# A change to a kernel

A Trainium2 kernel in raw Bass. Each change is traced through the code before it is run; then its result is given, and at the end why.

## The inputs

From the reference program:

~~~python
D_MODEL = 1024
BATCH = 1
SEQ = 512
DEPTH = 2
N_MIXERS = 2
N_NSA_LAYERS = (DEPTH + 1) // 2
N_HGRN_LAYERS = DEPTH // 2
NSA_HEADS = 16
NSA_KV_GROUPS = 4
NSA_GROUP_SIZE = NSA_HEADS // NSA_KV_GROUPS
NSA_HEAD_DIM = D_MODEL // NSA_HEADS
NSA_Q_DIM = NSA_HEADS * NSA_HEAD_DIM
NSA_KV_DIM = NSA_KV_GROUPS * NSA_HEAD_DIM
NSA_IN_DIM = NSA_Q_DIM + 6 * NSA_KV_DIM + 3 * NSA_HEADS
CMP_BLOCK = 32
CMP_STRIDE = 16
SEL_BLOCK = 64
N_SELECT = 8
WINDOW = 512
Q_BLOCK = 32
FORCED_SCORE = 1.0e4
REL_BUCKETS = 32
REL_MAX_DISTANCE = 1024
HGRN_EXPAND = 128
HGRN_HEADS = D_MODEL // HGRN_EXPAND
HGRN_KEY_DIM = HGRN_EXPAND
HGRN_VALUE_DIM = D_MODEL // HGRN_HEADS
HGRN_F_DIM = HGRN_HEADS * HGRN_KEY_DIM
HGRN_IN_DIM = 2 * HGRN_F_DIM + 2 * D_MODEL
HGRN_CHUNK = 32
MOE_GROUPS = 4
MOE_EXPERTS_PER_GROUP = 4
MOE_EXPERTS = MOE_GROUPS * MOE_EXPERTS_PER_GROUP
MOE_TOP_K = 2
MOE_FF = 512
MOE_ROW_BLOCK = 128
NORM_EPS = 1e-6
HEAD_DIM = 64
D_FF = 2752
A_HEADS = 6
A_WIDTH = 384
def setup_inputs(seed=0):
    out = dict(first_inputs(seed))
    for name, value in second_inputs(seed + 1).items():
        if name != "x":
            out[name + "_2"] = value
    return out
def setup_inputs(seed=0):
    import zlib
    import numpy as np
    out = dict(_drawn_inputs(seed))
    spreads = {}
    factors = {'norm_g': 3.33,
     'nsa_q_gain': 8.0,
     'nsa_k_gain': 8.0,
     'nsa_cmp_pe': 6.578,
     'hgrn_lower_bounds': 7.655,
     'hgrn_out_gain': 6.9,
     'ffn1_norm_2': 3.292,
     'rwkv_a0_2': 2.866,
     'rwkv_k_k_2': 8.0,
     'rwkv_k_a_2': 4.81,
     'rwkv_ln_w_2': 5.805,
     'rwkv_ln_b_2': 8.0,
     'rwkv_vres_mu_2': 44.427,
     'rwkv_v0_2': 67.989,
     'dsa_kv_norm_2': 8.0,
     'ffn2_norm_2': 4.671,
     'final_norm_2': 22.117}
    for name, (base, spread) in spreads.items():
        noise = np.random.default_rng([zlib.crc32(name.encode()), seed]).standard_normal(out[name].shape)
        drawn = base * np.exp(spread * noise) if base else spread * noise
        out[name] = jnp.asarray(drawn.astype(out[name].dtype))
    for name, factor in factors.items():
        out[name] = (out[name] * factor).astype(out[name].dtype)
    return out
~~~

## The kernel

This version passes the check below. Parts that the changes do not touch are left out, as marked.

~~~python
from contextlib import ExitStack
from itertools import chain
import numpy as np
import concourse.bass as bass
from concourse import mybir
ALU = mybir.AluOpType
ACT = mybir.ActivationFunctionType
F32 = mybir.dt.float32
F32R = mybir.dt.float32r
I32 = mybir.dt.int32
AX = mybir.AxisListType.X
NEG = -1.0e30
BUCKET_STARTS = [0, 1, 2, 3, 4, 5, 6, 7, 8, 9, 10, 11, 12, 13, 14, 15, 16, 21, 27, 35, 46, 59, 77,
                 99, 128, 166, 216, 280, 363, 470]
NSLOT = 2
SLOT = 4096
# ... lines 17 to 21 left out
NG = NB - TAIL
# ... lines 23 to 45 left out
class Signal:
    def __init__(self, sem, step=1):
        self.sem, self.step, self.table = sem, step, {}
        self.begin(False)
    def begin(self, final):
        self.n, self.final = 0, final
    def mark(self, *key):
        self.n += self.step
        if key:
            self.table[key] = self.n
        return self.sem, self.step
    def also(self, *key):
        self.table[key] = self.n
    def at(self, *key):
        return self.sem, self.table[key] if self.final else 0
class Engine(Signal):
    def start(self, e):
        self.e, self.known = e, {}
    def wait_ge(self, sem, value):
        if value > self.known.get(id(sem), 0):
            self.known[id(sem)] = value
            self.e.wait_ge(sem, value)
    def chain(self):
        self.wait_ge(self.sem, self.n)
class Count:
# ... lines 71 to 74 left out
    reciprocal = tensor_tensor_scan = copy_predicated = max = match_replace = tensor_tensor_reduce = op
# ... lines 76 to 83 left out
    def take(self, key, *ends):
        i = self.n % len(self.bufs)
        self.n += 1
        self.place[key], self.before_it[key], self.ends[i] = i, self.ends[i], ends
        return self.bufs[i]
    def buf(self, key):
        return self.bufs[self.place.get(key, 0)]
    def before(self, key):
        return [signal.at(*event) for signal, *event in self.before_it[key]]
# ... lines 93 to 103 left out
def pipeline(n, *stages):
    for t in range(n + len(stages) - 1):
        for s, f in enumerate(stages):
            if f is not None and 0 <= t - s < n:
                f(t - s)
def steps(n, *stages):
    for t in range(n + len(stages) - 1):
        for s, f in enumerate(stages):
# ... lines 112 to 114 left out
def build(nc, T, out):
    ctx = ExitStack()
    with ctx:
        def sb(name, shape, dt=F32):
            return ctx.enter_context(nc.sbuf_tensor(name, shape, dt))
        def sem(name):
            return ctx.enter_context(nc.semaphore(name))
# ... lines 122 to 125 left out
        slot_bufs = [sb(f"slot{i}", [128, SLOT])[:, :] for i in range(NSLOT)]
        xT = sb("xT", [128, 8, 512])
        hflat, hflat_r = both("hT", 4096)
        hT, hTr = (x[:, :].rearrange("p (k t) -> p k t", k=8) for x in (hflat, hflat_r))
        wbuf, wbuf_r = both("wbuf", SLOT)
# ... lines 131 to 138 left out
        arena, arena_r = both("arena", ARENA)
        psum = [ctx.enter_context(nc.psum_tensor(f"ps{i}", [128, 512], F32)) for i in range(8)]
        rdram = nc.dram_tensor("rdram", (16, 640), F32).ap()
        skew = nc.dram_tensor("skew", (16, 128 * 641), F32).ap()
        hrow = nc.dram_tensor("hrow", (512, 1024), F32).ap()
        yrow = [nc.dram_tensor(f"yrow{i}", (NG * 128, 1024), F32).ap() for i in range(2)]
        pe, act, dve, pool = (Engine(sem(f"{n}_done")) for n in ("pe", "act", "dve", "pool"))
        sp = Engine(sem("sp_none"))
        weights_in = [Signal(sem(f"weights_in{i}"), 16) for i in range(NSLOT + 5)]
        consts_in, x_in, inputs_in = (Signal(sem(n), 16) for n in ("consts_in", "x_in", "inputs_in"))
# ... lines 149 to 154 stand in the diff
        combined = [Signal(sem(f"combined{i}"), 16) for i in range(8)]
# ... lines 156 to 162 stand in the diff
            rings.append(Ring(bufs))
            return rings[-1]
        slots = ring(list(zip(slot_bufs, weights_in)))
        def banks(*which):
            return ring([psum[i][:, :] for i in which])
        all_banks = banks(*range(8))
        class Banks:
            def __init__(self, stage):
                self.stage = stage
            def take(self, key, *ends):
                return all_banks.take((self.stage, key), *ends)
            def buf(self, key):
                return all_banks.buf((self.stage, key))
            def before(self, key):
                return all_banks.before((self.stage, key))
# ... lines 178 to 184 left out
        class Arena:
            def __init__(self, at=0, end=ARENA):
                self.at, self.end = at, end
            def r(self, *shape):
                self.at += -self.at % 64
                return self.f(*shape, of=arena_r)
            def f(self, *shape, of=arena):
                n = int(np.prod(shape))
                assert self.at + n <= self.end, (self.at, n, self.end)
                ap = of[:, self.at:self.at + n]
                self.at += n
                if len(shape) == 2:
                    ap = ap.rearrange("p (a b) -> p a b", a=shape[0])
                if len(shape) == 3:
                    ap = ap.rearrange("p (a b c) -> p a b c", a=shape[0], b=shape[1])
                return ap
        def sm(name, a=0, b=None):
            o, w = SOFF[name]
            return small[:, o + a:o + (w if b is None else b)]
# ... lines 204 to 206 left out
        ident, ones, blk = cn("ident"), cn("ones"), cn("blk")
        eps, geps, ceps, qeps = tiny[:, 0:1], tiny[:, 1:2], tiny[:, 2:3], tiny[:, 3:4]
# ... lines 209 to 222 left out
        def tiles_job(src, kt=8, n=4):
            return (src, n * kt * 128, [(j * kt * 128 + k * 128, min(4, kt - k) * 128) for j in range(n)
                                        for k in range(0, kt, 4)])
        def halves_job(src, order=(1, 0)):
# ... lines 227 to 229 left out
        def fetch(s, key, src, cols, *ends):
            buf, arrived = slots.take(key, *ends)
            for end in slots.before(key):
                sp.wait_ge(*end)
            s.dma_start(buf[:, 0:cols], src).then_inc(*arrived.mark(*key))
# ... lines 235 to 245 left out
        def cut_hi(a, c, i):
# ... lines 247 to 250 left out
            src, arrived = slots.buf((c.name, "job", j))
            act.wait_ge(*arrived.at(c.name, "job", j))
# ... lines 253 to 255 left out
            a.activation(hi[:, 0:w], src[:, off:off + w], ACT.Copy).then_inc(*act.mark(c.name, "hi", i))
        def cut_lo(v, c, i):
# ... lines 258 to 261 left out
            src, _ = slots.buf((c.name, "job", j))
# ... lines 263 to 266 left out
        def lin3_pe(p, c, ps, pieces, name, count, rh, rl, end, kt=8, ready=None, first=0, stacked=False):
# ... lines 268 to 309 left out
        def tok3_pe(p, c, ps, pieces, name, width, rh, rl, end, ready=None):
            bank = [ps.take((*name, t4), end(t4)) for t4 in range(4)]
            for t4 in range(4):
                for e in ps.before((*name, t4)):
                    pe.wait_ge(*e)
            for k in range(8):
                n = next(pieces)
                hi, lo = (x[:, 0:width] for x in pairs.buf((c.name, n)))
                pe.wait_ge(*dve.at(c.name, "lo", n))
                if ready is not None:
                    pe.wait_ge(*ready(k))
                hi_cols, lo_cols = (by_halves(x) if width == 512 else x for x in (hi, lo))
                for t4 in range(4):
                    o, cs = bank[t4][:, 0:width], slice(t4 * 128, t4 * 128 + 128)
                    p.matmul(o, rh[:, k, cs], hi_cols, start=k == 0, stop=False, skip_group_check=True)
                    p.matmul(o, rl[:, k, cs], hi_cols, start=False, stop=False, skip_group_check=True)
                    t = p.matmul(o, rh[:, k, cs], lo_cols, start=False, stop=k == 7, skip_group_check=True)
                t.then_inc(*pe.mark(c.name, "used", n))
            pe.also(*name)
# ... lines 329 to 343 left out
        def rms_act(a, name, ps, m, dst, bias=None, split=False):
# ... lines 345 to 359 left out
        def rms_dve(v, name, m, dst, gain, bias=None, lo=None):
# ... lines 361 to 451 left out
        def group_pe(p, key, ps, mat, sq):
            bank = ps.take((*key, "ssq"), (act, *key, "root"))
            for e in ps.before((*key, "ssq")):
                pe.wait_ge(*e)
            pe.wait_ge(*act.at(*key, "sq"))
            p.matmul(bank[:, 0:sq.shape[-1]], mat, sq, start=True, stop=True, skip_group_check=True) \
                .then_inc(*pe.mark(*key, "ssq"))
        def group_act(a, key, ps, src, sq, rs, n):
            a.activation(sq, src, ACT.Square).then_inc(*act.mark(*key, "sq"))
            act.wait_ge(*pe.at(*key, "ssq"))
            a.activation(rs, ps.buf((*key, "ssq"))[:, 0:sq.shape[-1]], ACT.Sqrt, scale=1.0 / n, bias=eps) \
                .then_inc(*act.mark(*key, "root"))
        def group_dve(v, key, dst, src, rs, gain):
            dve.wait_ge(*act.at(*key, "root"))
            v.reciprocal(rs, rs).then_inc(*dve.mark())
            dve.chain()
            if gain is None:
                v.tensor_tensor(dst, src, rs, ALU.mult).then_inc(*dve.mark(*key, "normed"))
            else:
                v.scalar_tensor_tensor(out=dst, in0=src, scalar=gain, in1=rs, op0=ALU.mult, op1=ALU.mult) \
                    .then_inc(*dve.mark(*key, "normed"))
# ... lines 473 to 481 left out
        def ada_pe(p, ps, groups):
            for group in groups:
# ... lines 484 to 487 left out
                for s, (j, sl) in enumerate(group):
                    src, arrived = slots.buf(("ada", j, sl)) if group in late else pre.slices[sl]
# ... lines 490 to 521 left out
        def ada_dve(v, ps, groups):
            for group in groups:
# ... lines 524 to 526 left out
                dve.wait_ge(*pe.at("ada col", j, at))
                v.tensor_tensor(modv[:, j, at * 4:at * 4 + 4 * n], ps.buf(("ada col", j, at))[:, 0:4 * n],
                                sm("ada_b", j * 24 + at * 4, j * 24 + at * 4 + 4 * n), ALU.add) \
                    .then_inc(*dve.mark("ada", j, at))
                if (j, 3) in group:
                    dve.chain()
                    v.scalar_tensor_tensor(out=Acol[:, j, :], in0=modv[:, j, 8:16], scalar=1.0,
                                           in1=sm("norm_g", 8 * j, 8 * j + 8), op0=ALU.add, op1=ALU.mult) \
                        .then_inc(*dve.mark("ada all", j))
                yield
        pre = Stage("pre")
        ar = Arena()
        Rb = ar.f(16, 512)
        pre.slices = [(arena[:, 4096 + i * SLOT:4096 + (i + 1) * SLOT], weights_in[NSLOT + i]) for i in range(4)]
        ar = Arena(20480)
        pre.sq, pre.rs, pre.tmp = [ar.f(512), ar.f(512)], ar.f(512), [ar.f(512), ar.f(512)]
        arow = arena[:, ARENA - 1152:ARENA - 640]
        pre.rrow, pre.OH, pre.tbl = ar.f(640), ar.f(640), ar.f(16)
        pre.z = arena[:, 0:4096].rearrange("p (k t) -> p k t", k=8)
        pre.ps = Banks("pre")
        pre.cuts = None
        def pre_sp(s, cuts):
            s.dma_start(small[:, 0:EARLY], T["small"][:, 0:EARLY]).then_inc(*consts_in.mark("all"))
            s.dma_start(const[:, :], T["const"]).then_inc(*consts_in.mark("all"))
            s.dma_start(xT[:, :, :], T["x"]).then_inc(*x_in.mark("all"))
            for j, sl in chain(*early):
                dst, arrived = pre.slices[sl]
                s.dma_start(dst, T["ada"][j * 6 + sl]).then_inc(*arrived.mark("ada", j, sl))
            fetch_job(s, cuts, 0)
            fetch_job(s, cuts, 1)
            for dst, src in ((small[:, EARLY:], T["small"][:, EARLY:]), (masks[:, :, :], T["masks"]),
                             (pre.OH[0:33, :], T["onehot"]), (pre.tbl[0:33, :], T["tbl"])):
                s.dma_start(dst, src).then_inc(*inputs_in.mark("all"))
        def pre_pe(p):
# ... lines 561 to 563 left out
            for k in range(8):
                pe.wait_ge(*act.at("pre", "sq", k))
                p.matmul(bank, ones, pre.sq[k % 2], start=k == 0, stop=k == 7, skip_group_check=True) \
                    .then_inc(*pe.mark("pre", "ssq", k))
# ... lines 568 to 571 left out
        def pre_row_pe(p):
            pe.wait_ge(*inputs_in.at("all"))
            for hf in range(2):
# ... lines 575 to 577 left out
                p.matmul(bank[0:16, 0:320], pre.tbl[0:33, :], pre.OH[0:33, hf * 320:hf * 320 + 320], start=True,
                         stop=True, skip_group_check=True).then_inc(*pe.mark("pre", "row", hf))
        def pre_act(a, cuts):
            act.wait_ge(*consts_in.at("all"))
            act.wait_ge(*dve.at("pre", "consts"))
            a.activation(cond, sm("c"), ACT.Silu).then_inc(*act.mark("cond"))
            act.wait_ge(*x_in.at("all"))
            for k in range(8):
                if k > 1:
                    act.wait_ge(*pe.at("pre", "ssq", k - 2))
                a.activation(pre.sq[k % 2], xT[:, k, :], ACT.Square).then_inc(*act.mark("pre", "sq", k))
            act.wait_ge(*pe.at("pre", "ssq", 7))
            a.activation(pre.rs, pre.ps.buf("ssq"), ACT.Sqrt, scale=1.0 / 1024, bias=eps).then_inc(*act.mark("pre", "root"))
# ... lines 591 to 594 left out
            act.wait_ge(*dve.at("ada all", 0))
            for k in range(8):
                act.wait_ge(*dve.at("pre", "z", k))
                a.activation(hTr[:, k, :], pre.z[:, k, :], ACT.Identity, scale=Acol[:, 0, k:k + 1], bias=modv[:, 0, k:k + 1]) \
                    .then_inc(*act.mark("pre", "h", k))
        def pre_dve(v, cuts, lo):
            v.memset(eps, 1e-6).then_inc(*dve.mark())
# ... lines 602 to 605 left out
            dve.wait_ge(*consts_in.at("all"))
            v.tensor_reduce(which, ident.rearrange("p (a s) -> p s a", a=4)[:, 0:6, :], AX, ALU.add).then_inc(*dve.mark())
# ... lines 608 to 611 left out
            v.reciprocal(pre.rs, pre.rs).then_inc(*dve.mark())
            dve.chain()
            for k in range(8):
                v.tensor_tensor(pre.z[:, k, :], xT[:, k, :], pre.rs, ALU.mult).then_inc(*dve.mark("pre", "z", k))
# ... lines 616 to 625 left out
            def low(k):
                dve.wait_ge(*act.at("pre", "h", k))
                dve.wait_ge(*dve.at("pre", "whole", k))
                v.tensor_tensor(lo[:, k, :], pre.tmp[k % 2], hTr[:, k, :].bitcast(F32), ALU.subtract) \
                    .then_inc(*dve.mark("pre", "lo", k))
            pipeline(8, whole, low)
        def pre_row_dve(v):
            for hf in range(2):
                dve.wait_ge(*pe.at("pre", "row", hf))
                v.tensor_copy(pre.rrow[0:16, hf * 320:hf * 320 + 320], pre.ps.buf(("row", hf))[0:16, 0:320]) \
                    .then_inc(*dve.mark("pre", "row", hf))
        nsa = Stage("nsa")
        ar = Arena()
        ar.at = 8192
        nsa.hl = Arena().r(8, 512)
        nsa.q = ar.f(8, 512)
        nsa.ks, nsa.kw = ar.f(2, 512), ar.f(2, 512)
        nsa.vt = ar.f(4, 512)
        nsa.gate = ar.f(4, 48)
        nsa.kcmp, nsa.vcmp = ar.f(2, 32), ar.f(2, 4, 64)
        nsa.hid = ar.f(4, 32)
        nsa.pev = ar.f(2)
        nsa.qr, nsa.qs, nsa.qneg = ar.f(8, 4, 2), ar.f(8, 4, 2), ar.f(8, 4, 2)
        mark = ar.at
# ... lines 650 to 655 stand in the diff
        def bias_skew(s, side):
            sp.wait_ge(*bias_row_out.at("all"))
            s.dma_start(bass.AP(skew.tensor, 8 * side * 82048, [[82048, 8], [641, 128], [1, 640]]),
                        bass.AP(rdram.tensor, 8 * side * 640, [[640, 8], [0, 128], [1, 640]])).then_inc(*skewed[side].mark("all"))
        def bias_load(s, side):
            sp.wait_ge(*skewed[side].at("all"))
            s.dma_start(Rb[:, 8 - 8 * side:16 - 8 * side, :],
                        bass.AP(skew.tensor, 8 * side * 82048 + 127, [[640, 128], [82048, 8], [1, 512]])) \
                .then_inc(*bias_in[side].mark("all"))
        def nsa_norm(i):
            dst = (nsa.ks if i < 2 else nsa.kw)[:, i % 2, :] if i < 4 else nsa.q[:, i - 4, :]
            return dst, sm("k_gain", 1, 2) if i < 2 else sm("k_gain", 2, 3) if i < 4 else sm("q_gain")
        def nsa_proj_sp(s):
            fetch_job(s, nsa.cuts, 2)
            sp.wait_ge(*dve.at("pre", "row", 1))
            s.dma_start(rdram, pre.rrow[0:16, :]).then_inc(*bias_row_out.mark("all"))
# ... lines 672 to 683 stand in the diff
            def q_sums(i):
                bank = nsa.ps.take(("q sums", i), (act, "nsa", "q root", i))
                for e in nsa.ps.before(("q sums", i)):
# ... lines 687 to 692 stand in the diff
            pre_row_pe(p)
            for i in range(12):
                lin3_pe(p, nsa.cuts, nsa.ps, pieces, ("nsa", "proj", i), 1, hTr, nsa.hl,
                        lambda _: (act, "nsa", "norm", i, "sq"))
                if 0 < i < 5:
# ... lines 698 to 705 stand in the diff
            pe.wait_ge(*act.at("nsa", "sigmoid"))
            for t4 in range(4):
# ... lines 708 to 748 stand in the diff
                cut_hi(a, c, 2 * i + 3)
                cut_hi(a, c, 2 * i + 4)
                act.wait_ge(*pe.at("nsa", "raw", i))
                a.activation(in_halves((nsa.kc if i < 2 else nsa.vc)[:, i % 2, :]), by_pairs(nsa.ps.buf(("nsa", "raw", i))),
                             ACT.Copy).then_inc(*act.mark("nsa", "raw", i))
            def squares(i):
                sq, bank = in_halves(nsa.raw[i % 2][0]), by_pairs(nsa.ps.buf(("nsa", "proj", i, 0)))
# ... lines 756 to 758 left out
                else:
                    a.activation(in_halves(nsa_norm(i)[0]), bank, ACT.Identity, scale=nsa_norm(i)[1]).then_inc(*act.mark())
                if i > 1:
                    act.wait_ge(*(pe.at("nsa", "norm", i - 2, "ssq") if i < 6 else pe.at("nsa", "q sums", i - 2)))
                a.activation(sq, bank, ACT.Square).then_inc(*act.mark("nsa", "norm", i, "sq"))
            def root(i):
                if i < 4:
                    rs = nsa.raw[i % 2][1]
                    if i > 1:
                        act.wait_ge(*dve.at("nsa", "norm", i - 2, "normed"))
                    act.wait_ge(*pe.at("nsa", "norm", i, "ssq"))
                    a.activation(rs, nsa.ps.buf(("nsa", "norm", i, "ssq")), ACT.Sqrt, scale=1.0 / 64, bias=eps) \
                        .then_inc(*act.mark("nsa", "norm", i, "root"))
                else:
                    act.wait_ge(*pe.at("nsa", "q sums", i))
                    a.activation(nsa.qr[:, i - 4].rearrange("p a b -> p (a b)"), nsa.ps.buf(("q sums", i))[:, 0:8], ACT.Sqrt,
                                 bias=qeps).then_inc(*act.mark("nsa", "q root", i))
            for i in range(12):
                cut_hi(a, c, 2 * i + 11)
# ... lines 778 to 810 stand in the diff
            for buf, of in ((nsa.kcf, "pe_k"), (nsa.vcf, "pe_v")):
                v.tensor_copy(buf[:, 1024:1056], sm(of)).then_inc(*dve.mark())
            v.memset(nsa.vcmp, 0.0).then_inc(*dve.mark("nsa", "vcmp zero"))
            for i in range(4):
                cut_lo(v, c, 2 * i + 3)
                cut_lo(v, c, 2 * i + 4)
            pre_row_dve(v)
            def norm(i):
                dst, gain = nsa_norm(i)
# ... lines 820 to 861 stand in the diff
        att.raw, att.cmp = wbuf[:, 2048:2304], wbuf[:, 3840:4096]
        att.rows = [by_branch(x) for x in (wbuf[:, 2304:2816], wbuf[:, 2816:3840], ar.f(1536), ar.f(2048))]
        att.turned = [ar.f(1536), ar.f(2048)]
        att.st = [ar.f(24) for _ in range(4)]
        att.rooted = [wbuf[:, i * 1024:i * 1024 + 1024].rearrange("p (a b) -> p a b", a=2) for i in range(2)]
        att.ps = banks(0, 1, 2, 3, 4, 5)
        att.ada = banks(6)
        att.out = banks(7)
        att.lo = arena_r[:, 8192:12288].rearrange("p (k t) -> p k t", k=8)
# ... lines 871 to 890 left out
        def att_pe(p):
            edge(pe, "att")
            extra = ada_pe(p, att.ada, late)
            def scores(u):
# ... lines 895 to 898 left out
                for b in (1, 2):
                    keys = nsa.ks if b == 1 else nsa.kw
                    for half, rows in enumerate(halves):
# ... lines 902 to 907 left out
                if qt == 0:
                    for t4 in range(4):
                        for half, rows in enumerate(halves):
                            t = p.matmul(att.ps.buf(("scores", u, 0, half))[:, 256 + t4 * 32:287 + t4 * 32],
                                         nsa.q[rows, tile, t4 * 128:t4 * 128 + 128], nsa.kcmp[rows, tile // 4, 0:31],
                                         start=True, stop=True, skip_group_check=True)
                    t.then_inc(*pe.mark("att", "scores", u, 2))
            def turn(u):
# ... lines 916 to 927 left out
                if qt == 0:
# ... lines 929 to 931 left out
                    pe.wait_ge(*dve.at("att", "scaled", u, "cmp"))
# ... lines 933 to 935 left out
                    t.then_inc(*pe.mark("att", "turned", u, "cmp"))
            def values(u):
# ... lines 938 to 943 left out
                if qt == 0:
                    pe.wait_ge(*act.at("att", "turned", u, "cmp"))
# ... lines 946 to 976 left out
        def att_act(a, cuts):
# ... lines 978 to 987 left out
            def cmp_exps(u):
                act.wait_ge(*dve.at("att", "top", u))
                a.activation(att.cmp, att.cmp, ACT.Exp).then_inc(*act.mark("att", "exp", u))
# ... lines 991 to 1044 left out
        def att_dve(v, cuts):
# ... lines 1046 to 1048 left out
            def bias(u, b):
# ... lines 1050 to 1066 left out
                dve.wait_ge(*bias_in[tile // 4].at("all"))
# ... lines 1068 to 1090 left out
            def scale(u):
# ... lines 1092 to 1147 left out
                pool.wait_ge(*bias_in[tile // 4].at("all"))
                pool.wait_ge(*act.at("nsa", "q root", tile + 4))
# ... lines 1150 to 1161 left out
        def res_pe(p, m, moe):
            pe.also("edge", m.name)
            pieces = iter(range(16))
# ... lines 1165 to 1264 left out
        def moe_sp(s, m):
# ... lines 1266 to 1271 left out
            def load(b, i):
                dst, arrived = m.w.take((b, i), (act, n, "hi", b, i, 3), (dve, n, "lo", b, i, 3))
# ... lines 1274 to 1276 left out
                src = T["moe"][which, i, :, :].rearrange("a p c -> (a p) c")
# ... lines 1278 to 1309 left out
        def moe_hi(a, m, piece):
            n, (b, part, j) = m.name, piece
            src, arrived = m.w.buf((b, part))
# ... lines 1313 to 1317 left out
        def moe_lo(v, m, piece):
            n, (b, part, j) = m.name, piece
            src, _ = m.w.buf((b, part))
# ... lines 1321 to 1549 left out
        def moe_act(a, m, norm=None, cuts=None):
# ... lines 1551 to 1567 left out
            for t4 in range(1, 4):
                for hf in range(2):
                    act.wait_ge(*pe.at(n, "row", t4, hf))
                    a.activation(m.rows[:, t4, hf * 512:hf * 512 + 512], m.rps.buf((t4, hf)), ACT.Copy,
                                 scale=m.rs[:, t4:t4 + 1]).then_inc(*act.mark(n, "row", t4, hf))
# ... lines 1573 to 1608 left out
            def y_hi(b):
# ... lines 1610 to 1612 left out
                for hf in range(2):
                    a.activation(m.yh[b - NG][:, hf * 512:hf * 512 + 512], ps.buf(("y", b, hf)), ACT.Copy,
                                 scale=m.share[:, b - NG:b - NG + 1]).then_inc(*act.mark(n, "y hi", b, hf))
# ... lines 1616 to 1662 left out
        def moe_dve(v, m, norm=None, cuts=None):
# ... lines 1664 to 1921 left out
        hg.hl = Arena(ARENA - 4096).r(8, 512)
        hg.root, hg.rs = tiny[:, 44:48], tiny[:, 48:52]
        ar = Arena()
# ... lines 1925 to 1927 left out
        hg.raw = Arena(2560).f(1024)
        ar = Arena(4 * 4096)
        hg.R0, hg.rows = ar.f(2, 8, 128), ar.f(2, 8, 128)
        hg.spans = Arena(5 * 4096).r(1024)
        ar = Arena(5 * 4096 + 1024)
        hg.places = ar.f(320)
        hg.after, hg.diag1 = hg.places[:, 0:128], hg.places[:, 288:320]
# ... lines 1935 to 1939 left out
        ar = Arena(ARENA - 4096)
        hg.hi, hg.kx = [ar.r(4, 128) for _ in range(2)], [ar.f(512) for _ in range(2)]
        hg.AT, hg.ke, hg.sq, hg.St = ar.f(512), ar.f(384), ar.f(512), [ar.f(128) for _ in range(3)]
        hg.X = [hflat[:, i * 2048:i * 2048 + 2048] for i in range(2)]
        hg.cuts = Cuts("hgrn", [rows_job(T["hgrn"][i], 512) for i in range(4)]
                       + [tiles_job(T["hgrn"][4 + i]) for i in range(4)])
        hg.ps = Banks("hgrn")
# ... lines 1947 to 1951 left out
        hg.cuts.next = hg.out
# ... lines 1953 to 2018 left out
        def hg_proj_pe(p):
# ... lines 2020 to 2028 left out
            pieces = iter(range(len(hg.cuts.pieces)))
# ... lines 2030 to 2049 left out
        def hg_proj_act(a):
# ... lines 2051 to 2056 left out
            for k in range(8):
                act.wait_ge(*dve.at("hgrn", "whole", k))
                a.activation(hTr[:, k, :], hg_tmp(k), ACT.Identity,
                             bias=modv[:, 2, k:k + 1]).then_inc(*act.mark("hgrn", "x hi", k))
# ... lines 2061 to 2119 left out
                v.scalar_tensor_tensor(out=hg_tmp(k), in0=xT[:, k, :], scalar=Acol[:, 2, k:k + 1], in1=hg.ps.buf("factor"),
                                       op0=ALU.mult, op1=ALU.mult).then_inc(*dve.mark("hgrn", "whole", k))
# ... lines 2122 to 2482 left out
                v.tensor_copy(hg.ss[:, 4 * h:4 * h + 4], hg.misc.buf(("sums", h))[:, 0:4]).then_inc(*dve.mark("hgrn", "sums", h))
# ... lines 2484 to 2591 left out
        def ffn_pe(p, m):
            n, nm = m.name, m.norm
            pieces = iter(range(len(m.cuts.pieces)))
            def emptied(part):
                return lambda i: (dve, n, "up" if i % 2 or (part, i) == (2, 10) else "gate", part, i // 2)
            def normed(k):
# ... lines 2598 to 2837 left out
        def mix_proj_pe(p, m):
            n, nm = m.name, m.norm
            pieces = iter(range(len(m.cuts.pieces)))
# ... lines 2841 to 2879 left out
        def mix_proj_act(a, m):
            n, c = m.name, m.cuts
            side = index_act(a, m)
            for s in range(len(m.order) + 2):
# ... lines 2884 to 2886 left out
                if 0 < s <= len(m.order):
                    i = m.order[s - 1]
                    if i is None:
                        for t4 in range(4):
                            act.wait_ge(*pe.at(n, "tok"))
                            a.activation(m.rv[:, t4, :], m.ps.buf((n, "tok", t4))[:, 0:256], ACT.Identity,
                                         scale=rs_col[:, t4:t4 + 1]).then_inc(*act.mark(n, "tok", t4))
# ... lines 2894 to 2933 left out
        def mix_proj_dve(v, m):
            n, c = m.name, m.cuts
            side = index_dve(v, m)
            def scaled(i):
                if i is None:
                    for t4 in range(4):
                        dve.wait_ge(*act.at(n, "tok", t4))
                        col = rs_col[:, t4:t4 + 1]
# ... lines 2942 to 2946 left out
                dst, bank, row = in_halves(m.dsts[i]), by_pairs(m.ps.buf((n, "proj", i))), in_halves(rs_row)
# ... lines 2948 to 2997 left out
        def ret_pe(p, m):
            n = m.name
            for z in range(4):
# ... lines 3001 to 3003 left out
                src = m.rq[:, z, :] if z < 2 else m.rk[:, z - 2, :]
# ... lines 3005 to 3140 left out
        def index_act(a, m):
            n = m.name
            for qt in range(1, 4):
                w = (qt + 1) * 128
                for h in range(8):
# ... lines 3146 to 3153 left out
                    a.activation(x, m.ps.buf(("index", qt, h))[:, 0:w], ACT.Relu,
                                 scale=0.125 * 8 ** -0.5).then_inc(*act.mark(n, "relu", qt, h))
# ... lines 3156 to 3317 left out
        def dsa_dve(v, m):
# ... lines 3319 to 3331 left out
            def scale(u):
# ... lines 3333 to 3345 left out
            def take(key, *end):
                bank = ps.take(key, *end)
                for e in ps.before(key):
                    pe.wait_ge(*e)
                return bank
# ... lines 3351 to 3399 left out
        def rwkv_in_act(a, m):
# ... lines 3401 to 3408 left out
            for i in range(3):
                for j, dst in ((1, m.a), (0, m.lw), (2, m.g)):
# ... lines 3411 to 3414 left out
                    else:
                        a.activation(dst[:, i, :], bank, ACT.Sigmoid,
                                     bias=sm(("w0", "a0")[j], 3 * l + i, 3 * l + i + 1)).then_inc(*act.mark(n, "lora", i, j))
# ... lines 3418 to 3430 left out
            for i in range(3):
                a.activation(m.kt[i], m.a[:, i, :], ACT.Identity, scale=sm("ka", 3 * l + i, 3 * l + i + 1),
                             bias=m.omk[:, i:i + 1]).then_inc(*act.mark(n, "kt", i))
# ... lines 3434 to 3525 left out
            def take(what, end):
                bank = [m.cps.take((what, i, r), end(r)) for r in range(2)]
                for r in range(2):
                    for e in m.cps.before((what, i, r)):
                        pe.wait_ge(*e)
                return bank
# ... lines 3532 to 3655 left out
            def take(key, *end):
                bank = ps.take(key, *end)
                for e in ps.before(key):
                    pe.wait_ge(*e)
                return bank
# ... lines 3661 to 3921 left out
        fin.norm = Norm("fin norm", None, lambda k: dve.at("ffn11", "down", 2, k))
        fin.ps = Banks("fin")
# ... lines 3924 to 4083 left out
def constants():
# ... lines 4085 to 4103 left out
    masks = np.zeros((128, 7, 128), np.int32)
# ... lines 4105 to 4110 left out
    onehot = np.zeros((33, 640), f)
# ... lines 4112 to 4130 left out
    return np.concatenate([x.astype(f) for x in out] + [x.astype(np.int32).view(f) for x in placed]
                          + [(s == u).astype(f)], axis=1)
def lay_out(a):
# ... lines 4134 to 4138 left out
    out["x"] = np.ascontiguousarray(a["x"][0].T.reshape(8, 128, 512).transpose(1, 0, 2))
    out["tbl"] = np.concatenate([a["rel_bias"], np.full((1, 16), NEG, f)], axis=0)
    out["ada"] = _rows(a["ada_w"].reshape(4, 1024, 6, 512).transpose(0, 2, 1, 3))
    w = a["nsa_w_in"][0]
    qc = np.concatenate([np.arange(64) + (g * 4 + r) * 64 for aa in range(2) for r in range(4)
                         for g in (2 * aa, 2 * aa + 1)])
    cols = np.concatenate([np.arange(1024, 1536), np.arange(1536, 1792), np.arange(2048, 2304), qc])
    out["nsa"] = np.concatenate([_tiles(w[:, cols], 4),
# ... lines 4147 to 4156 stand in the diff
                                  _tiles(hw[:, 0:1024], 4), _tiles(hw[:, 3072:4096], 4)], axis=0)
    span = spans()
    out["spans"] = np.concatenate([_halved(span[:, 0:1024]), span[:, 1024:]], axis=1)
    out["hgrn_out"] = _tiles(a["hgrn_w_out"][0], 4)
    m1 = _rows(a["moe_w1"]).reshape(32, 1, 128, 4096)
    m3 = _rows(a["moe_w3"]).reshape(32, 1, 128, 4096)
    m2 = _rows(a["moe_w2"]).reshape(32, 1, 128, 4096)
    out["moe"] = _halved(np.concatenate([m1, m3, m2], axis=1))
    gus, downs = [], []
    for p in ("ffn1", "ffn2"):
        for l in range(2):
            g, u = a[p + "_w_gate_2"][l], a[p + "_w_up_2"][l]
            gu = np.stack([x[:, 0:2688].reshape(1024, 21, 128) for x in (g, u)], axis=2).reshape(1024, 5376)
# ... lines 4170 to 4176 left out
    for l in range(2):
# ... lines 4178 to 4180 left out
        extra = a["rwkv_vres_w_in_2"][0] if l else np.zeros((1024, 16), f)
# ... lines 4182 to 4185 left out
        wins.append(_tiles(wa.reshape(1024, 28, 128)[:, tiles].reshape(1024, 3584), 4))
# ... lines 4187 to 4195 left out
    s["k_gain"] = np.tile(a["nsa_k_gain"][0], (1, 2)).T
    s["pe_k"] = np.tile(a["nsa_cmp_pe"][0, 0], (1, 2)).T
    s["pe_v"] = np.tile(a["nsa_cmp_pe"][0, 1], (1, 2)).T
    s["w2k"], s["w2v"] = _bd(a["nsa_cmp_w2"][0, 0]), _bd(a["nsa_cmp_w2"][0, 1])
# ... lines 4200 to 4221 left out
def kernel(**inputs):
# ... lines 4223 to 4227 left out
    T = {k[3:]: nc.dram_tensor(k, v.shape, mybir.dt.from_np(v.dtype), kind="ExternalInput").ap()
# ... lines 4229 to 4234 left out
~~~

## The check

Each version is built for the chip and then run in the instruction-level simulator with its race detector on. The run must end, and the outputs must be finite and agree with the reference within bounds. A version can fail by a data race, a semaphore race, a deadlock, NaN or inf, wrong values, a read of memory that it has not written, or a refusal by the build. The simulator fills memory that was never written with NaN and refuses most reads of bytes that still belong to an earlier tile. The race detector takes semaphore waits and drains, with what follows from them, as order. Queue order serves between TensorE's matmuls and transposes, except in the row-tile case below; on another engine it does not order a compute instruction's write after an earlier compute instruction's read, whatever the distance. It also counts as data races, when nothing orders them, two engines on one PSUM bank and 32-partition quadrant, reads included; two matmuls from different row tiles of one tiling mode into one bank and quadrant; and two Pool instructions in which different Q7 cores both read or both write the same 16 partitions, the cores being counted from each operand's start partition. A wait on an engine's compute instruction covers its earlier compute instructions. Most reads of SBUF or PSUM bytes last written under another tensor's name are refused, padding included.

## Change 1, to the kernel above

~~~diff
--- before.py
+++ after.py
@@ -149,6 +149,7 @@
         bias_row_out = Signal(sem("bias_row_out"), 16)
         skewed = [Signal(sem(f"skewed{i}"), 16) for i in range(2)]
         bias_in = [Signal(sem(f"bias_in{i}"), 16) for i in range(2)]
+        cmp_in = Signal(sem("cmp_in"), 16)
         tokens_out = Signal(sem("tokens_out"), 16)
         gathered = [Signal(sem(f"gathered{i}"), 16) for i in range(2)]
         rows_out = [Signal(sem(f"rows_out{i}"), 16) for i in range(2)]
@@ -156,7 +157,7 @@
         decay_in, rot_in = Signal(sem("decay_in"), 16), Signal(sem("rot_in"), 16)
         spans_in, places_in = (Signal(sem(n), 16) for n in ("spans_in", "places_in"))
         result_out = Signal(sem("result_out"), 16)
-        signals = [*weights_in, consts_in, x_in, inputs_in, bias_row_out, *skewed, *bias_in, tokens_out, *gathered, *rows_out,
+        signals = [*weights_in, consts_in, x_in, inputs_in, bias_row_out, *skewed, *bias_in, cmp_in, tokens_out, *gathered, *rows_out,
                    *combined, decay_in, rot_in, spans_in, places_in, result_out]
         rings = []
         def ring(bufs):
@@ -650,6 +651,8 @@
         nsa.kcf, nsa.vcf = ar.f(1056), ar.f(1056)
         nsa.kc, nsa.vc = (x[:, 0:1024].rearrange("p (a b) -> p a b", a=2) for x in (nsa.kcf, nsa.vcf))
         nsa.raw = [[ar.f(512), ar.f(512)] for _ in range(2)]
+        nsa.cmpw = ar.f(2, 32, 64)
+        nsa.csq, nsa.crs = (nsa.kcf[:, i:i + 64].rearrange("p (a b) -> p a b", a=2) for i in (0, 64))
         nsa.cuts = Cuts("nsa", [tiles_job(T["nsa"][i]) for i in range(4)]
                         + [tiles_job(T["nsa"][5][:, 0:1024], n=1), rows_job(T["nsa"][4], 512)])
         nsa.ps = Banks("nsa")
@@ -672,12 +675,13 @@
             fetch_job(s, nsa.cuts, 3)
             for side in range(2):
                 bias_skew(s, side)
+            sp.wait_ge(*dve.at("pre", "lo", 7))
+            sp.wait_ge(*pe.at("ada col", 0, 0))
+            s.dma_start(nsa.cmpw.rearrange("p a b c -> p (a b c)"), T["cmp1"]).then_inc(*cmp_in.mark("all"))
             for j in range(4, 6):
                 fetch_job(s, nsa.cuts, j)
             sp.wait_ge(*pe.at("nsa", "raw", 0))
             bias_load(s, 0)
-            for side in range(2):
-                fetch(s, ("cmp1", side), T["cmp1"][side], SLOT, (pe, "nsa", "cmp1", side))
             sp.wait_ge(*pe.at("nsa", "v"))
             bias_load(s, 1)
         def nsa_proj_pe(p):
@@ -687,6 +691,33 @@
                     pe.wait_ge(*e)
                 pe.wait_ge(*act.at("nsa", "norm", i, "sq"))
                 factors_pe(p, bank, lambda _: nsa.raw[i % 2][0], 1, (0,)).then_inc(*pe.mark("nsa", "q sums", i))
+            def compress(side):
+                buf = (nsa.kcf, nsa.vcf)[side]
+                bank = nsa.ps.take(("cmp1", side), (act, "nsa", "hid", side, 1))
+                for e in nsa.ps.before(("cmp1", side)):
+                    pe.wait_ge(*e)
+                pe.wait_ge(*cmp_in.at("all"))
+                pe.wait_ge(*act.at("nsa", "raw", 3))
+                for j in range(32):
+                    for rows in (slice(0, 64), slice(64, 128)):
+                        t = p.matmul(bank[rows, 0:65], nsa.cmpw[rows, side, j, :], buf[rows, j:j + 1025:16], start=j == 0,
+                                     stop=j == 31, skip_group_check=True)
+                t.then_inc(*pe.mark("nsa", "cmp1", side))
+            def compressed(aa):
+                bank = nsa.ps.take(("kcmp", aa), (act, "nsa", "kcmp", aa))
+                for e in nsa.ps.before(("kcmp", aa)):
+                    pe.wait_ge(*e)
+                pe.wait_ge(*act.at("nsa", "hid", 1, 1))
+                p.matmul(bank[:, 0:31], sm("w2k"), nsa.hid[:, aa, 0:31], start=True, stop=True, skip_group_check=True) \
+                    .then_inc(*pe.mark("nsa", "kcmp", aa))
+                bank = nsa.ps.take(("vcmp", aa), (dve, "nsa", "vcmp", aa))
+                for e in nsa.ps.before(("vcmp", aa)):
+                    pe.wait_ge(*e)
+                for z in range(4):
+                    half = z % 2
+                    t = p.matmul(bank[32 * z:32 * z + 31, 0:64], nsa.hid[:, 2 + aa, 0:31], sm("w2v", half * 64, half * 64 + 64),
+                                 start=True, stop=True, skip_group_check=True)
+                t.then_inc(*pe.mark("nsa", "vcmp", aa))
             pieces = iter(range(len(nsa.cuts.pieces)))
             lin3_pe(p, nsa.cuts, nsa.ps, pieces, ("nsa", "raw"), 4, hTr, nsa.hl, lambda i: (act, "nsa", "raw", i),
                     ready=lambda k: dve.at("pre", "lo", k))
@@ -698,8 +729,15 @@
                     group_pe(p, ("nsa", "norm", i - 1), nsa.ps, blk, nsa.raw[(i - 1) % 2][0])
                 elif i:
                     q_sums(i - 1)
+                if i == 9:
+                    for side in range(2):
+                        compress(side)
+            for aa in range(2):
+                compressed(aa)
             q_sums(11)
             lin3_pe(p, nsa.cuts, nsa.ps, pieces, ("nsa", "gates"), 1, hTr, nsa.hl, lambda _: (act, "nsa", "sigmoid"))
+            for aa in range(2):
+                group_pe(p, ("nsa", "cnorm", aa), nsa.ps, blk, nsa.csq[:, aa, 0:31])
             bank = nsa.ps.take("gates", (dve, "nsa", "gates"))
             for e in nsa.ps.before("gates"):
                 pe.wait_ge(*e)
@@ -708,41 +746,7 @@
                 t = p.transpose(bank[:, t4 * 48:t4 * 48 + 48], nsa.raw[0][0][0:48, t4 * 128:t4 * 128 + 128],
                                 ident[0:48, 0:48])
             t.then_inc(*pe.mark("nsa", "gates turned"))
-            tok3_pe(p, nsa.cuts, nsa.ps, pieces, ("nsa", "v"), 512, hTr, nsa.hl, lambda t4: (dve, "nsa", "v", t4))
-            for side, buf in enumerate((nsa.kcf, nsa.vcf)):
-                src, arrived = slots.buf(("cmp1", side))
-                w = src.rearrange("p (j c) -> p j c", j=32)
-                bank = nsa.ps.take(("cmp1", side), (dve, "nsa", "row", side))
-                for e in nsa.ps.before(("cmp1", side)):
-                    pe.wait_ge(*e)
-                pe.wait_ge(*arrived.at("cmp1", side))
-                pe.wait_ge(*act.at("nsa", "raw", 3))
-                for j in range(32):
-                    t = p.matmul(bank[0:65, 0:128], buf[:, j:j + 1025:16], w[:, j, :], start=j == 0, stop=j == 31,
-                                 skip_group_check=True)
-                t.then_inc(*pe.mark("nsa", "cmp1", side))
-                bank = nsa.ps.take(("cmp turned", side), (act, "nsa", "hid", side, 1))
-                for e in nsa.ps.before(("cmp turned", side)):
-                    pe.wait_ge(*e)
-                pe.wait_ge(*dve.at("nsa", "row", side))
-                p.transpose(bank[:, 0:65], nsa.raw[0][0][0:65, 0:128], ident[0:65, 0:65]) \
-                    .then_inc(*pe.mark("nsa", "cmp turned", side))
-            for aa in range(2):
-                bank = nsa.ps.take(("kcmp", aa), (act, "nsa", "kcmp", aa))
-                for e in nsa.ps.before(("kcmp", aa)):
-                    pe.wait_ge(*e)
-                pe.wait_ge(*act.at("nsa", "hid", 1, 1))
-                p.matmul(bank[:, 0:31], sm("w2k"), nsa.hid[:, aa, 0:31], start=True, stop=True, skip_group_check=True) \
-                    .then_inc(*pe.mark("nsa", "kcmp", aa))
-                group_pe(p, ("nsa", "cnorm", aa), nsa.ps, blk, nsa.raw[aa][0][:, 0:31])
-                bank = nsa.ps.take(("vcmp", aa), (dve, "nsa", "vcmp", aa))
-                for e in nsa.ps.before(("vcmp", aa)):
-                    pe.wait_ge(*e)
-                for z in range(4):
-                    half = z % 2
-                    t = p.matmul(bank[32 * z:32 * z + 31, 0:64], nsa.hid[:, 2 + aa, 0:31], sm("w2v", half * 64, half * 64 + 64),
-                                 start=True, stop=True, skip_group_check=True)
-                t.then_inc(*pe.mark("nsa", "vcmp", aa))
+            tok3_pe(p, nsa.cuts, nsa.ps, pieces, ("nsa", "v"), 512, hTr, nsa.hl, lambda t4: (act if t4 > 1 else dve, "nsa", "v", t4))
         def nsa_proj_act(a):
             c = nsa.cuts
             for i in range(4):
@@ -778,33 +782,38 @@
                 if i > 1:
                     root(i - 2)
                 cut_hi(a, c, 2 * i + 12)
+                if i == 10:
+                    for side in range(2):
+                        act.wait_ge(*dve.at("nsa", "pev", side))
+                        for aa in range(2):
+                            a.activation(nsa.hid[:, side * 2 + aa, 0:31],
+                                         nsa.ps.buf(("cmp1", side))[:, aa * 32:aa * 32 + 31], ACT.Silu,
+                                         bias=nsa.pev[:, side:side + 1]).then_inc(*act.mark("nsa", "hid", side, aa))
                 squares(i)
             root(10)
             root(11)
             cut_hi(a, c, 35)
+            for aa in range(2):
+                act.wait_ge(*pe.at("nsa", "kcmp", aa))
+                a.activation(nsa.kcmp[:, aa, 0:31], nsa.ps.buf(("kcmp", aa))[:, 0:31], ACT.Copy) \
+                    .then_inc(*act.mark("nsa", "kcmp", aa))
+            for aa in range(2):
+                act.wait_ge(*act.at("nsa", "kcmp", aa))
+                a.activation(nsa.csq[:, aa, 0:31], nsa.kcmp[:, aa, 0:31], ACT.Square).then_inc(*act.mark("nsa", "cnorm", aa, "sq"))
             cut_hi(a, c, 36)
+            for aa in range(2):
+                act.wait_ge(*pe.at("nsa", "cnorm", aa, "ssq"))
+                a.activation(nsa.crs[:, aa, 0:31], nsa.ps.buf(("nsa", "cnorm", aa, "ssq"))[:, 0:31], ACT.Sqrt, scale=1.0 / 64,
+                             bias=eps).then_inc(*act.mark("nsa", "cnorm", aa, "root"))
             act.wait_ge(*pe.at("nsa", "gates", 0))
             act.wait_ge(*pe.at("nsa", "q sums", 10))
             a.activation(in_halves(nsa.raw[0][0][0:48, :]), by_pairs(nsa.ps.buf(("nsa", "gates", 0))[0:48, :]),
                          ACT.Sigmoid).then_inc(*act.mark("nsa", "sigmoid"))
             for i in range(8):
                 cut_hi(a, c, 37 + i)
-            for side in range(2):
-                for aa in range(2):
-                    act.wait_ge(*dve.at("nsa", "pev", side))
-                    a.activation(nsa.hid[:, side * 2 + aa, 0:31],
-                                 nsa.ps.buf(("cmp turned", side))[:, aa * 32:aa * 32 + 31], ACT.Silu,
-                                 bias=nsa.pev[:, side:side + 1]).then_inc(*act.mark("nsa", "hid", side, aa))
-            for aa in range(2):
-                sq, rs = nsa.raw[aa]
-                act.wait_ge(*pe.at("nsa", "kcmp", aa))
-                a.activation(nsa.kcmp[:, aa, 0:31], nsa.ps.buf(("kcmp", aa))[:, 0:31], ACT.Copy) \
-                    .then_inc(*act.mark("nsa", "kcmp", aa))
-                act.chain()
-                act.wait_ge(*pe.at("nsa", "cmp turned", 1))
-                act.wait_ge(*pe.at("nsa", "q sums", 11))
-                act.wait_ge(*dve.at("nsa", "norm", 3, "normed"))
-                group_act(a, ("nsa", "cnorm", aa), nsa.ps, nsa.kcmp[:, aa, 0:31], sq[:, 0:31], rs[:, 0:31], 64)
+            for t4 in range(2, 4):
+                act.wait_ge(*pe.at("nsa", "v"))
+                a.activation(nsa.vt[:, t4, :], nsa.ps.buf(("nsa", "v", t4)), ACT.Copy).then_inc(*act.mark("nsa", "v", t4))
         def nsa_proj_dve(v):
             c = nsa.cuts
             dve.wait_ge(*inputs_in.at("all"))
@@ -820,42 +829,39 @@
                 group_dve(v, ("nsa", "norm", i), dst, dst, nsa.raw[i % 2][1], gain)
             for i in range(12):
                 cut_lo(v, c, 2 * i + 11)
+                if i == 10:
+                    for side in range(2):
+                        dve.wait_ge(*pe.at("nsa", "cmp1", side))
+                        v.tensor_copy(nsa.pev[:, side:side + 1], nsa.ps.buf(("cmp1", side))[:, 64:65]) \
+                            .then_inc(*dve.mark("nsa", "pev", side))
                 cut_lo(v, c, 2 * i + 12)
                 if 1 < i < 6:
                     norm(i - 2)
             cut_lo(v, c, 35)
+            for aa in range(2):
+                dve.wait_ge(*pe.at("nsa", "vcmp", aa))
+                dve.wait_ge(*dve.at("nsa", "vcmp zero"))
+                for z in range(4):
+                    zs = slice(32 * z, 32 * z + 31)
+                    v.tensor_copy(nsa.vcmp[zs, aa, z, :], nsa.ps.buf(("vcmp", aa))[zs, 0:64]) \
+                        .then_inc(*dve.mark("nsa", "vcmp", aa))
             cut_lo(v, c, 36)
+            dve.wait_ge(*act.at("nsa", "q root", 11))
+            x, y, z = (x.rearrange("p a b c -> p (a b c)") for x in (nsa.qr, nsa.qs, nsa.qneg))
+            v.reciprocal(y, x).then_inc(*dve.mark("nsa", "q scale"))
+            for aa in range(2):
+                kc0 = nsa.kcmp[:, aa, 0:31]
+                group_dve(v, ("nsa", "cnorm", aa), kc0, kc0, nsa.crs[:, aa, 0:31], sm("k_gain", 0, 1))
+            dve.wait_ge(*dve.at("nsa", "q scale"))
+            v.tensor_scalar(z, y, -1.0, None, ALU.mult).then_inc(*dve.mark("nsa", "q factor"))
             dve.wait_ge(*pe.at("nsa", "gates turned"))
             v.tensor_copy(nsa.gate, nsa.ps.buf("gates")[:, 0:192].rearrange("p (a b) -> p a b", a=4)) \
                 .then_inc(*dve.mark("nsa", "gates"))
             for i in range(8):
                 cut_lo(v, c, 37 + i)
-            for t4 in range(4):
+            for t4 in range(2):
                 dve.wait_ge(*pe.at("nsa", "v"))
                 v.tensor_copy(nsa.vt[:, t4, :], nsa.ps.buf(("nsa", "v", t4))).then_inc(*dve.mark("nsa", "v", t4))
-            for side in range(2):
-                dve.wait_ge(*pe.at("nsa", "cmp1", side))
-                if side:
-                    dve.wait_ge(*pe.at("nsa", "cmp turned", 0))
-                v.tensor_copy(nsa.raw[0][0][0:65, 0:128], nsa.ps.buf(("cmp1", side))[0:65, 0:128]) \
-                    .then_inc(*dve.mark("nsa", "row", side))
-                dve.wait_ge(*pe.at("nsa", "cmp turned", side))
-                v.tensor_copy(nsa.pev[:, side:side + 1], nsa.ps.buf(("cmp turned", side))[:, 64:65]) \
-                    .then_inc(*dve.mark("nsa", "pev", side))
-            for aa in range(2):
-                kc0 = nsa.kcmp[:, aa, 0:31]
-                group_dve(v, ("nsa", "cnorm", aa), kc0, kc0, nsa.raw[aa][1][:, 0:31], sm("k_gain", 0, 1))
-                dve.wait_ge(*dve.at("nsa", "vcmp zero"))
-                dve.wait_ge(*pe.at("nsa", "vcmp", aa))
-                for z in range(4):
-                    zs = slice(32 * z, 32 * z + 31)
-                    v.tensor_copy(nsa.vcmp[zs, aa, z, :], nsa.ps.buf(("vcmp", aa))[zs, 0:64]) \
-                        .then_inc(*dve.mark("nsa", "vcmp", aa))
-            dve.wait_ge(*act.at("nsa", "q root", 11))
-            x, y, z = (x.rearrange("p a b c -> p (a b c)") for x in (nsa.qr, nsa.qs, nsa.qneg))
-            v.reciprocal(y, x).then_inc(*dve.mark())
-            dve.chain()
-            v.tensor_scalar(z, y, -1.0, None, ALU.mult).then_inc(*dve.mark("nsa", "q factor"))
         ar.at = mark
         att = Stage("att")
         att.units = [(tile, qt) for tile in range(8) for qt in range(4)]
@@ -4147,10 +4153,7 @@
                                  _halved(_rows(np.concatenate([w[:, 1792:2048], w[:, 2304:2560]], axis=1))),
                                  _tiles(_pad(w[:, 2560:2608], 512), 4)], axis=0)
     cw = a["nsa_cmp_w1"][0].reshape(2, 32, 64, 64)
-    cmp1 = np.zeros((2, 128, 32, 128), f)
-    cmp1[:, 0:64, :, 0:64] = cw.transpose(0, 2, 1, 3)
-    cmp1[:, 64:128, :, 64:128] = cw.transpose(0, 2, 1, 3)
-    out["cmp1"] = cmp1.reshape(2, 128, 4096)
+    out["cmp1"] = np.tile(cw.transpose(2, 0, 1, 3).reshape(64, 4096), (2, 1))
     out["nsa_out"] = _tiles(a["nsa_w_out"][0][qc], 4)
     hw = a["hgrn_w_in"][0]
     out["hgrn"] = np.concatenate([*[_halved(_rows(hw[:, a:a + 512])) for a in (1024, 1536, 2048, 2560)],
~~~

### Trace

1. The diff, hunk by hunk.
 - Adds the DMA signal `cmp_in` and lists it in `signals`.
 - Adds arena views: `nsa.cmpw` (4096 columns) and `nsa.csq`, `nsa.crs` inside `kcf`.
 - SP: one DMA to `cmpw` behind two waits; two `fetch` calls for `cmp1` leave the slot ring.
 - PE: `compress` at `i == 9`, `compressed` after the loop, `cnorm` sums after the gates, `v` last.
 - ACT: `hid` at `i == 10`; `kcmp`, `csq`, `crs` around cuts 35 and 36; `vt` 2 and 3 at the end.
 - DVE: `pev` at `i == 10`, `vcmp` copies after cut 35, q factors and `cnorm` after cut 36, `vt` 0 and 1 last.
 - Host: `cmp1` becomes (128, 4096).

2. Arena addresses. From 8192: `q` to 12288, `ks`/`kw` to 14336, `vt` to 16384, `gate` 16576, `kcmp` 16640, `vcmp` 17152, `hid` 17280, `pev` 17282, q factors 17474 (`mark`). Then `kcf`/`vcf` to 19586, `raw` to 21634, `cmpw` to 25730. `ARENA` stands in lines left out, so the bound cannot be formed. The `pre` buffers reach 24336 and `arow` starts at ARENA-1152, which suggests about 25488 or more. This stays a small open risk.

3. Does the `cmpw` DMA overwrite live `pre` data? Overlapped are the end of `pre.rs` (21504 to 22016), `pre.tmp` (to 23040), `rrow` (to 23680), `OH` (to 24320), `tbl` (to 24336) and perhaps `arow`.
 - `rs` and `tmp`: the last listed reader is `low(7)`, marked `("pre", "lo", 7)`, which SP awaits.
 - `rrow`: `bias_skew` waits for `bias_row_out`, the completed DMA that reads `rrow`, before the new DMA is issued.
 - `OH`, `tbl`: SP earlier waited for `dve.at("pre", "row", 1)`, whose DVE copy waited for the PE row matmul.
 - `arow`: SP waits for `pe.at("ada col", 0, 0)`. The `lo` wait also follows ACT's `h`, which waits for `("ada all", 0)`.
 Every printed reader is ordered.

4. Is the host layout the one that the matmul expects? `cw` is (side, j, d, c); `transpose(2, 0, 1, 3)` gives (d, side, j, c), flattened to 64 × 4096 and tiled to 128 rows. `cmpw[rows, side, j, :]` is therefore w[d, c] for both halves. The old block diagonal with a transpose gave rows 0:64 from the first half and 64:128 from the second; the new product gives the same directly. The moving slice `j:j + 1025:16` has 65 columns; at j = 31 the last is 1055, inside 1056. Column 64 is the `pe` column, and `aa*32` to `aa*32+31` holds the windows. The values agree.

5. Do the two row tiles of `compress` collide? Rows 0:64 write partitions 0:64 of the bank, rows 64:128 write 64:128. The Trainium skill's PSUM page says the `has_written` clear reaches the bank times the written quadrants, and that different quadrants are separate. So `start=j == 0` of one half leaves the other half alone, and row tiles never share a quadrant. `kcf` columns 1024:1056 were copied on DVE before `cut_lo(3)`, which PE awaited through later `lo` pieces; ACT's `raw` 3 and `cmp_in` are awaited.

6. Bank ring, counting takes from `raw` 0 as 1: `proj` 9 is 24, q sums 8 is 25, `cmp1` 0 and 1 are 26 and 27, `proj` 10 28, q sums 9 29, `proj` 11 30, q sums 10 31, `kcmp`/`vcmp` 32 to 35, q sums 11 36, gates 37, `cnorm` 38 and 39, turned gates 40, `v` 41 to 44. Each waits for the take eight earlier.
 - 26 and 27 need square 6 and root 5, both done by ACT trip 7.
 - 32 and 33 need square 9 and root 8; root 8 falls in ACT trip 10.
 - 34 and 35 need `hid` (0, 1) and (1, 1).
 - 36 to 39 need square 10, root 9, square 11, root 10.
 - 40 to 44 need `kcmp` 0, `vcmp` 0, `kcmp` 1, `vcmp` 1, root 11.

7. Can these waits close a cycle? Pieces: `proj` i uses 8+2i and 9+2i; the cut schedule points to four pairs in the ring. At trip 10, `cut_hi(31)` needs piece 27 used, in `proj` 9, and `cut_hi(32)` needs 28, in `proj` 10, which PE reaches after `compress`. `compress` needs only `cmp_in`, `raw` 3 and take 26 and 27's ends. DVE's `pev` follows `cut_lo(31)`; ACT's `hid` follows `pev`; PE's `compressed` follows `hid`. `root(11)` needs q sums 11, after `compressed`, which awaits nothing beyond square 9, root 8 and `hid`. `cut_hi(35)` needs piece 31 from `proj` 11, `cut_hi(36)` piece 32 from the gates. ACT's `kcmp` and `csq` precede PE's `cnorm`, whose roots precede the sigmoid. PE's turned gates need the sigmoid; DVE has passed `vcmp` before `v` wants it. No trip waits on its own successor. The SP load precedes jobs 4 and 5 and awaits only early work.

8. Is `csq` safe inside `kcf`? ACT writes it after `pe.at("nsa", "kcmp", aa)`; that covers both earlier `cmp1` groups. `crs` is written after the `ssq` wait. DVE rewrites `kcmp` after the ACT root, hence after the Square's read. DVE's reciprocal reads `crs` after that root, and `chain` orders the next use.

9. Bank sharing: DVE reads column 64 of a `cmp1` bank, then ACT reads the bank only after `dve.at("nsa", "pev", side)`. The bank's release names ACT `hid` (side, 1), which follows the DVE read. The `v` banks are split, 0 and 1 for DVE, 2 and 3 for ACT; no bank has two readers.

10. Do later readers see `vt` 2 and 3, now from ACT, and `vt` 0 and 1, now last on DVE? The waits of `values` are partly left out. The printed ones are `dve` "scaled" before a turn and `act` "turned" before values; each comes later on the engine that made the copies, and a wait covers earlier instructions. The body of `edge`, called in `edge(pe, "att")`, is left out. Any att line naming `dve.at("nsa", "v", 3)` would now lack its key; no printed line does.

11. Sigmoid still waits for q sums 10 before writing `raw[0][0]`, and the removed uses of `raw` take their waits with them. `q factor` waits for `q scale` explicitly. The slot ring loses two takes, and later fetches follow the ring's own records.

12. Weighing: no fault follows from the printed lines. The riskiest access is the `cmpw` DMA over `pre` scratch; the waits on `("pre", "lo", 7)`, `("ada col", 0, 0)` and `bias_row_out` close it. The arena bound and the att edge remain unseen. The forecast is a pass.

Verdict before the run: it passes the check (chance of passing: 77 in 100).

### Result

The version passed the check. It also gave the right result on a Trainium2 chip.

## Why change 1 passed

A near version failed with a data race:

~~~text
RaceCondition: Single-core race (core 0)
WRITE(arena) without proper synchronization with prior op WRITE(arena) that updates cmp_in to 16, but this WRITE only waited on cmp_in >= 0. The prior op is SDMA packets on HWDGE queue of SP (qSPDynamicHW) engines 0,1,2,3,4,5,6,7,8,9,10,11,12,13,14,15 (#18 on engine 0).
Prior Instruction I-77 :  SP DMACopy wait:S[pe_done]>=13 out=[dt.float32@arena_set+21440:[[26240, 128], [1, 4096]]] in=[dt.float32@in_cmp1_set:[[4096, 128], [1, 4096]]] queue=qSPDynamicHW mode=Copy oob_is_err=True cce_op=AluOpType.bypass single_packet=False ant_dge_precooked=True  update:S[cmp_in]+=16
[cut]
~~~

From that version to this one:

~~~diff
--- before.py
+++ after.py
@@ -652,6 +652,6 @@
         nsa.kc, nsa.vc = (x[:, 0:1024].rearrange("p (a b) -> p a b", a=2) for x in (nsa.kcf, nsa.vcf))
         nsa.raw = [[ar.f(512), ar.f(512)] for _ in range(2)]
-        nsa.cmpw = Arena(21440).f(2, 32, 64)
-        nsa.csq, nsa.crs = Arena(25536).f(2, 32), Arena(25600).f(2, 32)
+        nsa.cmpw = ar.f(2, 32, 64)
+        nsa.csq, nsa.crs = (nsa.kcf[:, i:i + 64].rearrange("p (a b) -> p a b", a=2) for i in (0, 64))
         nsa.cuts = Cuts("nsa", [tiles_job(T["nsa"][i]) for i in range(4)]
                         + [tiles_job(T["nsa"][5][:, 0:1024], n=1), rows_job(T["nsa"][4], 512)])
~~~

The easiest place to break was where `cmpw` sits in the arena: its DMA is issued early from SP, while ACT and DVE go on using `nsa.raw` as scratch.

Counting the printed shapes, `nsa.raw` covers columns 19586 to 21634, with `raw[1][1]` at 21122 to 21634. `nsa.cmpw = ar.f(2, 32, 64)` follows from the same allocator and takes 21634 to 25730, so it shares no column with `raw`. The message's row step of 26240 shows that this fits.

The near version used `Arena(21440).f(2, 32, 64)`, whose offset is the `arena_set+21440` in the message. Its 4096 columns laid 194 over the end of `raw[1][1]`. The second write waited only for `cmp_in >= 0`. The message does not name it; likely it is ACT's Sqrt in `root(1)`, which writes `nsa.raw[i % 2][1]` and has no wait on `cmp_in`. The rule, from the check and the message, is that two writes to the same bytes, unless both are TensorE matmuls or transposes outside the check's row-tile case, need the order of a semaphore wait or an explicit drain (for the SP DMA here, a wait); the allocator removes the shared bytes.

Over the older `pre` scratch the DMA is held by SP's earlier waits on `dve.at("pre", "row", 1)` and `bias_row_out`, and by `sp.wait_ge(*dve.at("pre", "lo", 7))` and `sp.wait_ge(*pe.at("ada col", 0, 0))`. `csq` and `crs`, now in `kcf`, are first written after `pe.at("nsa", "kcmp", aa)`, behind both `cmp1` groups.

The trace in hindsight. The forecast was right. Step 2 decided it: its addresses, recounted, put `raw` at 19586 to 21634 and `cmpw` at 21634 to 25730. It never drew the conclusion that this adjacency keeps the DMA off `raw`; step 12 named the `pre` scratch as the riskiest access instead. Step 6's take numbers, 24 to 44, recount correctly.



Step 2's open bound is settled: the row is 26240 columns, leaving 510. `arow`, which step 3 overlapped only "perhaps", is then 25088 to 25600, wholly inside `cmpw`; the pass shows that no racing use of it remains. Step 7's four pairs, and step 10's att readers and `edge`, rested on left-out lines; the pass shows only that they bring no fault in this version.

To carry over. When a DMA gets a new destination in a shared arena, add up the columns of the neighbouring scratch first, then check that the DMA waits for the older readers and writers of the bytes that it does cover.
